# A change to a kernel

A Trainium2 kernel in raw Bass for eight cores. Each change is traced through the code before it is run; then its result is given, and at the end why.

## The inputs

From the reference program:

~~~python
D_MODEL = 1024
BATCH = 8
SEQ = 2048
DEPTH = 1
GRID_W = 64
CTX_LEN = 256
MLSTM_HEADS = 4
MLSTM_DH = 128
MLSTM_W = MLSTM_HEADS * MLSTM_DH
MLSTM_CHUNK = 64
QK_CONV = 3
N_GATES = 4 * MLSTM_HEADS
ATTN_HEADS = 8
KV_HEADS = 2
ATTN_DH = 64
ATTN_W = ATTN_HEADS * ATTN_DH
KV_W = KV_HEADS * ATTN_DH
GQA_GROUP = ATTN_HEADS // KV_HEADS
WINDOW = 128
ATTN_BLOCK = 128
ROPE_BASE = 10000.0
ROPE_AXIS_PAIRS = ATTN_DH // 4
MIX_W = MLSTM_W + ATTN_W
IN_SPLITS = (2 * MLSTM_W, 3 * MLSTM_W, 4 * MLSTM_W, 4 * MLSTM_W + N_GATES,
             4 * MLSTM_W + N_GATES + ATTN_W, 4 * MLSTM_W + N_GATES + ATTN_W + KV_W)
IN_COLS = 4 * MLSTM_W + N_GATES + ATTN_W + 2 * KV_W
D_FF = 2816
FFN_CONV = 3
EPS = 1e-6
def setup_inputs(seed: int = 0) -> dict:
    key = jax.random.key(seed)
    ks = jax.random.split(key, 20)
    nrm = lambda k, shape, s: jax.random.normal(k, shape, jnp.float32) * s
    f_bias = jnp.linspace(3.0, 6.0, MLSTM_HEADS, dtype=jnp.float32)
    zero_h = jnp.zeros((MLSTM_HEADS,), jnp.float32)
    gate_base = jnp.stack([zero_h, f_bias, zero_h, f_bias]).reshape(-1)
    return {
        'x': nrm(ks[0], (BATCH, SEQ, D_MODEL), 1.0),
        'c': nrm(ks[1], (BATCH, D_MODEL), 1.0),
        'ctx': nrm(ks[2], (BATCH, CTX_LEN, D_MODEL), 1.0),
        'c_ctx': nrm(ks[3], (D_MODEL,), 1.0),
        'w_ada': nrm(ks[4], (DEPTH, D_MODEL, 6 * D_MODEL), 0.5 * D_MODEL ** -0.5),
        'b_ada': nrm(ks[5], (DEPTH, 6 * D_MODEL), 0.02),
        'norm_mix': 1.0 + nrm(ks[6], (DEPTH, D_MODEL), 0.02),
        'norm_ffn': 1.0 + nrm(ks[7], (DEPTH, D_MODEL), 0.02),
        'w_in': nrm(ks[8], (DEPTH, D_MODEL, IN_COLS), D_MODEL ** -0.5),
        'gate_b': gate_base[None, :] + nrm(ks[9], (DEPTH, N_GATES), 0.1),
        'qk_conv_w': nrm(ks[10], (DEPTH, QK_CONV, 2 * MLSTM_W), QK_CONV ** -0.5),
        'qk_conv_b': nrm(ks[11], (DEPTH, 2 * MLSTM_W), 0.02),
        'mlstm_norm': 1.0 + nrm(ks[12], (DEPTH, MLSTM_W), 0.02),
        'attn_sink': nrm(ks[13], (DEPTH, ATTN_HEADS), 0.5),
        'w_out': nrm(ks[14], (DEPTH, MIX_W, D_MODEL), MIX_W ** -0.5),
        'w_up': nrm(ks[15], (DEPTH, D_MODEL, 2 * D_FF), D_MODEL ** -0.5),
        'ffn_conv_w': nrm(ks[16], (DEPTH, FFN_CONV, D_FF), FFN_CONV ** -0.5),
        'ffn_conv_b': nrm(ks[17], (DEPTH, D_FF), 0.02),
        'w_down': nrm(ks[18], (DEPTH, D_FF, D_MODEL), D_FF ** -0.5),
        'final_norm': 1.0 + nrm(ks[19], (D_MODEL,), 0.02),
    }
~~~

## The kernel

This version passes the check below. Parts that the changes do not touch are left out, as marked.

~~~python
from contextlib import ExitStack
import numpy as np
import concourse.bass as bass
import concourse.mybir as mybir
from concourse.bass_utils import run_bass_kernel_spmd
F32 = mybir.dt.float32
BF16 = mybir.dt.bfloat16
U8 = mybir.dt.uint8
AF = mybir.ActivationFunctionType
ALU = mybir.AluOpType
AX = mybir.AxisListType
ENGS = ("pe", "act", "dve", "pool", "sp")
DT_SIZE = {F32: 4, BF16: 2}
D = 1024
L = 2048
NT = 16
CTXL = 256
NCT = 2
NTT = NT + NCT
KC = 8
DFF = 2816
NCG = 22
# ... lines 23 to 25 left out
ARENA = 207 * 1024
# ... lines 27 to 31 left out
    def take(self):
        return self.free.pop(0)
    def give(self, it):
        self.free.append(it)
class Req:
    def __init__(self, eng, needs=(), banks=0, rings=(), when=None):
        self.eng = eng
        self.needs = list(needs)
        self.banks = banks
        self.rings = list(rings)
        self.when = when
class KB:
    def __init__(self, n_dma_slots=16):
# ... lines 45 to 54 left out
        for q in ("sp", "act", "pool"):
            for i in range(self.nslots[q]):
                key = ("dma", q, i)
                self.sems[key] = self.es.enter_context(self.nc.semaphore("d_%s%d" % (q, i)))
                self.dma_slot_val[key] = 0
            self.dma_slot_next[q] = 0
        self.last_w = {}
# ... lines 62 to 64 left out
        self.arena = self.nc.alloc_sbuf_tensor("arena", [128, ARENA], U8)
# ... lines 66 to 69 left out
        self.dead = set()
        self.end_tokens = []
        self.efree = {e: 0.0 for e in ENGS}
# ... lines 73 to 78 stand in the diff
        size = int(np.prod(shape[1:])) * DT_SIZE[dt]
        start = at
        assert start % 4 == 0 and start + size <= ARENA, (name, start, size)
        old = [n for (n, s, e) in self.live if s < start + size and e > start and n != key]
        if old:
            self.alias.setdefault(key, set()).update(old)
        self.live.append((key, start, start + size))
        return self.nc.alloc_sbuf_tensor_at(name, list(shape), dt, offset=self.abase + start)
    def ps(self, name, shape, dt):
        return self.es.enter_context(self.nc.psum_tensor(name, list(shape), dt))
    def dram(self, name, shape, dt, kind):
        return self.nc.dram_tensor(name, list(shape), dt, kind=kind)
    def _alias_deps(self, name):
        s = self.alias_sum.get(name)
        if s is None:
            s = {}
            for on in self.alias[name]:
                self.dead.add(on)
                for k in self.keys_by_name.get(on, ()):
                    toks = list(self.readers.get(k, ()))
                    t = self.last_w.get(k)
# ... lines 100 to 106 left out
    def _deps(self, eng, reads, writes, psr=()):
# ... lines 108 to 130 left out
        wd = self.waited[eng]
# ... lines 132 to 152 left out
    def op(self, eng, fn, reads=(), writes=(), dur=0.2, accum=False):
        reads = list(reads)
        writes = list(writes)
        psr = [r for r in reads if isinstance(r, tuple) and r[0] == "ps"]
        waits, est = self._deps(eng, reads, [] if accum else writes, psr=psr)
        self.seq[eng] += 1
        tok = (eng, self.seq[eng])
        self.ops[eng].append((waits, fn, (eng, 1)))
        self._commit(tok, reads, writes)
        t0 = max(self.efree[eng], est + 0.06)
        self.efree[eng] = t0 + dur
        self.etime[tok] = t0 + dur + (0.2 if eng == "pe" else 0.04)
        return tok
    def dma(self, q, out, in_, reads=(), writes=(), kbytes=256, final=False):
        reads = list(reads)
        writes = list(writes)
        i = self.dma_slot_next[q]
        self.dma_slot_next[q] = (i + 1) % self.nslots[q]
        key = ("dma", q, i)
        waits, est = self._deps(q, reads, writes)
        pv = self.dma_slot_val[key]
        if pv > 0 and self.waited[q].get(key, 0) < pv:
            self.waited[q][key] = pv
            waits.append((key, pv))
        self.dma_slot_val[key] = pv + 16
        tok = (key, pv + 16)
        def fn(e, out=out, in_=in_):
            return e.dma_start(out=out, in_=in_)
        self.ops[q].append((waits, fn, (key, 16)))
        self._commit(tok, reads, writes)
        t0 = max(self.efree[q], est + 0.06)
        self.efree[q] = t0 + (0.95 if q == "pool" else 0.45)
        s = max(self.efree[q], self.dma_free[q])
        rate = 300.0 if s > 50.0 else 220.0 if q == "pool" else 120.0
        self.dma_free[q] = s + kbytes / rate
        self.etime[tok] = self.dma_free[q] + 2.0
        if final:
            self.end_tokens.append(tok)
        return tok
# ... lines 192 to 198 left out
    def est_key(self, k):
        t = self.last_w.get(k)
        e = self.etime.get(t, 0.0) if t is not None else 0.0
        for r in self.readers.get(k, ()):
            e = max(e, self.etime.get(r, 0.0))
        return e
    def _pairs(self):
        return [(b, b + 1) for b in range(0, 8, 2) if b in self.free_banks and b + 1 in self.free_banks]
    def _best_bank(self, n):
        f = self.free_banks
# ... lines 209 to 215 stand in the diff
        for b in bs:
            self.free_banks.remove(b)
        return bs[0]
    def give(self, b, n=1):
        for i in range(n):
            assert b + i not in self.free_banks
            self.free_banks.append(b + i)
    def start_of(self, rq):
        if rq.when is not None and not rq.when():
            return None
        for r in rq.rings:
# ... lines 227 to 229 left out
        for k in rq.needs:
            w = self.last_w.get(k)
            if w is None:
                return None
            t = max(t, self.etime.get(w, 0.0))
        if rq.banks:
            b = self._best_bank(rq.banks)
            if b is None:
                return None
            t = max(t, b[0])
# ... lines 240 to 246 stand in the diff
            if rq is not None:
                live.append([rank, g, rq])
        while live:
            best = None
            for s in live:
                t = self.start_of(s[2])
                if t is None:
                    continue
                c = (t + s[0], s[0])
                if best is None or c < best[0]:
                    best = (c, s)
            assert best is not None, ("stuck", [(s[0], s[2].eng, s[2].needs[:4], s[2].banks) for s in live][:12])
            s = best[1]
            rq = next(s[1], None)
            if rq is None:
                live.remove(s)
            else:
                s[2] = rq
# ... lines 265 to 300 left out
def t_dve(n):
    return 0.155 + n / 960.0
# ... lines 303 to 311 left out
def build():
    kb = KB()
# ... lines 314 to 332 left out
    wout_d = inp("w_out", [128, KC, D])
# ... lines 334 to 340 left out
    def ps1(b):
        return pp[b // 2][:, (b % 2) * 512:(b % 2) * 512 + 512]
    def ps2(b):
        return pp[b // 2][:, :]
    def psb(b):
        return pp[b // 2][:].bitcast(BF16)[:, (b % 2) * 1024:(b % 2) * 1024 + 1024]
    def PS(b):
        return ("ps", b)
# ... lines 349 to 354 left out
    cstf = A("cstf", [128, 4, 128], F32)
# ... lines 356 to 374 left out
    hxT = A("hxT", [128, KC, L], BF16)
    HXC_AT = top[0]
    hxTc = A("hxTc", [128, KC, CTXL], BF16)
# ... lines 378 to 393 left out
    gd = A("gd", [128, 3, NTT, 2, 4], F32)
# ... lines 395 to 398 left out
    R_AT = top[0]
    R_SZ = ARENA - R_AT
    tI, tU, tL, tO = 0, 1, 2, 3
    def blk(t):
        return TB_AT + t * TBS
    GAB_AT = blk(NT)
# ... lines 405 to 408 left out
    R3 = R2 + 8192
    R4 = R3 + 12288
# ... lines 411 to 415 left out
    NXN = 8
# ... lines 417 to 465 left out
    R_xnb = Ring([("xnb%d" % i) for i in range(NXN)])
    xof = {("xbuf%d" % i): xbuf[i] for i in range(4)}
    xnof = {("xnb%d" % i): xnb[i] for i in range(NXN)}
# ... lines 469 to 492 left out
    def norm_group(sis, xof_, ring, dst, t0, hkeys, sc_i, sh_i, pat, xd=None):
        xd = xn_of if xd is None else xd
        n = len(sis)
        per = 8 // n
        for c0_ in range(0, KC, per):
            if c0_ == 0:
                yield Req("pe", [("scsh", sc_i), ("scsh", sh_i), "identb"], banks=1, when=lambda: all(s_ in xd for s_ in sis))
            else:
                yield Req("pe", banks=1)
            yield from norm_bank(sis, xof_, dst, t0, hkeys, sc_i, sh_i, pat, xd, c0_, per, n)
        for s_ in sis:
            ring.give(xd[s_])
    def norm_bank(sis, xof_, dst, t0, hkeys, sc_i, sh_i, pat, xd, c0_, per, n):
# ... lines 506 to 519 left out
        for eng in ("act", "dve"):
            if eng not in last:
                continue
            yield Req(eng, [PS(b)])
# ... lines 524 to 530 stand in the diff
                    kb.op("act", lambda e, c=c, src=src, d_=d_: e.activation(d_, src, AF.Identity, bias=scsh[:, sh_i, c:c + 1], scale=scsh[:, sc_i, c:c + 1]),
                          reads=[PS(b), ("scsh", sc_i), ("scsh", sh_i)], writes=wk, dur=t_act(w, 2))
                else:
                    kb.op("dve", lambda e, c=c, src=src, d_=d_: e.tensor_scalar(d_, src, scsh[:, sc_i, c:c + 1], scsh[:, sh_i, c:c + 1], ALU.mult, ALU.add),
# ... lines 535 to 543 stand in the diff
            ins = None
            for j in range(nj):
                for k in range(KC):
                    ins = e.matmul(ps1(b)[:, j * 2:(j + 1) * 2], piece(k, j), sc2[:, k, :], start=(k == 0), stop=(k == KC - 1))
            return ins
        kb.op("pe", mm, reads=pkeys + ["sc2"], writes=[PS(b)], dur=0.03 * nj * KC)
        kb.op("dve", lambda e: e.tensor_tensor(modfm[:, q, j0:j0 + nj, :], ps1(b)[:, 0:2 * nj].rearrange("p (j c) -> p j c", c=2),
                                               badafm[:, q * 8 + j0:q * 8 + j0 + nj].unsqueeze(2).to_broadcast([128, nj, 2]), ALU.add),
              reads=[PS(b), "badafm"], writes=[("modfm", q, j0)])
        kb.give(b)
    def ada_first():
        for q in (1, 0):
            ks = ["wada0_%d" % (4 * q + i) for i in range(4)]
            yield Req("pe", ks + ["sc2", "badafm"], banks=1)
# ... lines 558 to 560 left out
        kb.op("dve", lambda e: e.scalar_tensor_tensor(scsh[:, 2, :], modfm[:, 1, :, 1], 1.0, nm, ALU.add, ALU.mult),
              reads=M1 + ["vecs"], writes=[("scsh", 2)])
        kb.op("dve", lambda e: e.tensor_copy(scsh[:, 3, :], modfm[:, 0, :, 1]), reads=M0, writes=[("scsh", 3)])
        kb.op("dve", lambda e: e.scalar_tensor_tensor(scsh[:, 0, :], modfm[:, 1, :, 0], 1.0, nm, ALU.add, ALU.mult),
              reads=M1 + ["vecs"], writes=[("scsh", 0)])
        kb.op("dve", lambda e: e.tensor_copy(scsh[:, 1, :], modfm[:, 0, :, 0]), reads=M0, writes=[("scsh", 1)])
    def hx_of(ti):
        if ti < NCT:
            return (lambda k: hxTc[:, k, ti * 128:(ti + 1) * 128]), HXC(ti)
        t = ti - NCT
        return (lambda k: hxT[:, k, t * 128:(t + 1) * 128]), HX(t)
    def mm8(b, lhs, rhs, n, reads, c0=0):
        def mm(e):
            ins = None
            for k in range(KC):
                ins = e.matmul(ps1(b)[:, c0:c0 + n], lhs(k), rhs(k), start=(k == 0), stop=(k == KC - 1))
            return ins
        kb.op("pe", mm, reads=reads, writes=[PS(b)], dur=t_pe(n, KC))
# ... lines 579 to 592 left out
    def kvg_tile(ti, i2):
# ... lines 594 to 608 left out
        yield Req("pe", ["krb%d" % i2], banks=1)
# ... lines 610 to 616 left out
        kb.made.add(("kv", ti))
    def qa_tile(t, i2):
        lhs, hk_ = hx_of(t + NCT)
        yield Req("pe", hk_ + ["wqa", "ropet", "identb"], banks=1)
# ... lines 621 to 623 left out
        rope(ps1(b), 8, t, qrb[i2][:], PS(b), "qrb%d" % i2, rt1[i2], rt2[i2], "rt1_%d" % i2, "rt2_%d" % i2)
        kb.give(b)
        yield Req("pe", ["qrb%d" % i2], banks=1)
# ... lines 627 to 629 left out
        kb.op("act", lambda e: e.copy(ya[t][:], psb(b2)[:, 0:512].rearrange("p (g t) -> p g t", g=4)),
              reads=[PS(b2)], writes=["ya%d" % t], dur=0.6)
        kb.give(b2)
        kb.made.add(("qa", t))
    def lane(tiles, fn, *more):
        for t in tiles:
            yield from fn(t, *more)
    W0 = ["wada0_%d" % i for i in range(8)]
    PAT = ["act", "dve", "dve", "act", "dve", "dve", "act", "dve"]
    xgate = {0: [W0[4]], 1: [W0[6]], 2: [W0[7]], 3: [W0[0]], 4: [W0[2]]}
    sig = []
    for ci in range(NCT):
# ... lines 642 to 651 stand in the diff
        yield Req("sp", [W0[6]])
        kb.dma("sp", ropet[:], rope_d, reads=[W0[6]], writes=["ropet"], kbytes=1024)
        yield Req("pool", [W0[7]])
        kb.dma("pool", wkvg[:], wkvg_d, reads=[W0[7]], writes=["wkvg"], kbytes=1114)
        kb.op("pool", lambda e: e.memset(va1[:, :, :, 64:65], 1.0), writes=[("va1", "ones")])
        yield Req("pool", [W0[2]])
        kb.dma("pool", wqa[:], wqa_d, reads=[W0[2]], writes=["wqa"], kbytes=2048)
        yield Req("sp", [W0[3]])
        later_consts()
    sig.append((0.0, consts1()))
    sig.append((0.0, ada_first()))
    for i in range(2):
        sig.append((0.3, lane(range(i, NTT, 2), kvg_tile, i)))
        sig.append((0.6, lane(range(i, NT, 2), qa_tile, i)))
    qT = kb.sb("qT", [128, 4, L], BF16, QK_AT)
    kT = kb.sb("kT", [128, 4, L], BF16, QK_AT + 16384)
    wv = kb.sb("wv", [128, KC, 512], BF16, R2)
    wo = kb.sb("wo", [128, KC, 512], BF16, R0)
    NAD = 3
    adst = [kb.sb("adst%d" % i, [128, KC, 256], BF16, R3 + 4096 * i) for i in range(NAD)]
    v1c = [kb.sb("v1c%d" % i, [128, 4, 129], BF16, V1C_AT + 1056 * i) for i in range(NCT)]
    Cst = kb.sb("Cst", [128, 2, 4, 129], F32, Cst_at)
    v1 = [kb.sb("v1_%d" % t, [128, 4, 129], BF16, blk(t)) for t in range(NT)]
    og = [kb.sb("og%d" % t, [128, 512], BF16, blk(t) + 1056) for t in range(NT)]
    c0 = [kb.sb("c0_%d" % t, [128, 4, 129], BF16, blk(t) + 2080) for t in range(NT)]
    def V1(ti):
        return v1c[ti] if ti < NCT else v1[ti - NCT]
    def V1K(ti):
        return "v1c%d" % ti if ti < NCT else "v1_%d" % (ti - NCT)
    R_acc = Ring(["acc%d" % i for i in range(NAC)])
    R_wq = Ring(["wq%d" % i for i in range(NWQ)])
    bufof = {}
# ... lines 684 to 707 left out
    def conv_piece(j, g):
# ... lines 709 to 744 left out
        if g >= 0:
            dst, dk = (qT if j < 4 else kT)[:, jj, o0:o1], ("qT" if j < 4 else "kT", jj, g)
        else:
            dst, dk = kTc[:, jj, :], ("kTc", jj)
# ... lines 749 to 755 left out
    def ada_quarter(q, qu):
        yield Req("pool", rings=[R_ad])
        a = R_ad.take()
        buf = bufof[a]
        kb.dma("pool", buf[:], wada_d[q][:, :, qu * 256:(qu + 1) * 256], writes=[a], kbytes=1024)
        yield Req("pe", [a], banks=1)
# ... lines 762 to 764 left out
    def ada_rest(i):
        yield Req("pool", when=lambda: all(s_ in xn_of for s_ in range(NTT)))
        for n in range(i, len(QUARTERS), NAD):
            yield from ada_quarter(*QUARTERS[n])
    def ada_last():
# ... lines 770 to 772 left out
        kb.op("dve", lambda e: e.scalar_tensor_tensor(scsh[:, 4, :], modfm[:, 4, :, 0], 1.0, nf, ALU.add, ALU.mult),
              reads=M4 + ["vecs"], writes=[("scsh", 4)])
        kb.op("dve", lambda e: e.tensor_copy(scsh[:, 5, :], modfm[:, 3, :, 0]), reads=M3, writes=[("scsh", 5)])
    sig.append((0.1, load_wq()))
    for i in range(5):
        sig.append((1.5, conv_lane()))
    for i in range(NAD):
        sig.append((0.3, ada_rest(i)))
    sig.append((0.3, ada_last()))
    kb.run(sig)
    kb.op("dve", lambda e: e.tensor_scalar(gainh[:], gainh[:], 0.5, None, ALU.mult), reads=["gainh"], writes=["gainh"], dur=0.5)
    def spread(q, dst, dkey, diag, gkey):
        M = [("modfm", q, j) for j in (0, 2, 4, 6)]
        yield Req("dve", M + ["cstf"])
# ... lines 787 to 802 stand in the diff
        kb.op("act", lambda e, d_=d_: e.activation(lfs[:, :, d_, :], gview[:, :, 1 + 2 * d_, :], AF.Exp, scale=-1.0),
              reads=GS, writes=[("lfs", d_)])
    kb.op("act", lambda e: e.activation(lfs[:], lfs[:], AF.Ln, bias=1.0), reads=[("lfs", 0), ("lfs", 1)], writes=[("lfs", 0), ("lfs", 1)])
    bg = kb.take()
    def mmg(e):
        e.matmul(ps1(bg)[:, 0:72], cstf[:, tU, :], lfs[:, :, 0, :], start=True, stop=True)
        e.matmul(ps1(bg)[:, 72:144], cstf[:, tL, :], lfs[:, :, 1, :], start=True, stop=True)
        return e.matmul(ps1(bg)[:, 144:288], cstf[:, tO, :], lfs[:], start=True, stop=True)
    kb.op("pe", mmg, reads=["cstf", ("lfs", 0), ("lfs", 1)], writes=[PS(bg)])
    for d_ in range(2):
        cum = ps1(bg)[:, 72 * d_:72 * (d_ + 1)].rearrange("p (t h) -> p t h", h=4)
        kb.op("act", lambda e, d_=d_, cum=cum: e.activation(gd[:, 0, :, d_, :], cum, AF.Exp, bias=-LNK),
              reads=[PS(bg)], writes=[("gd", 0, d_)])
        kb.op("dve", lambda e, d_=d_, cum=cum: e.tensor_tensor(tmpc[:, :, d_, :], cum, gview[:, :, 2 * d_, :], ALU.add),
              reads=[PS(bg)] + GS, writes=[("tmpc", d_)])
    kb.op("act", lambda e: e.activation(gd[:, 1, :, :, :], tmpc[:], AF.Exp), reads=[("tmpc", 0), ("tmpc", 1)], writes=[("gd", 1)])
    kb.op("act", lambda e: e.activation(gd[:, 2, :, :, :], ps1(bg)[:, 144:288].rearrange("p (t d h) -> p t d h", d=2, h=4), AF.Exp, scale=-1.0),
          reads=[PS(bg)], writes=[("gd", 2)])
    kb.give(bg)
    kb.op("act", lambda e: e.activation(esink[:], esink[:], AF.Exp), reads=["esink"], writes=["esink"])
    kb.op("pool", lambda e: e.memset(Cst[:], 0.0), writes=[("Cst", 0), ("Cst", 1)], dur=1.0)
    for ti in range(NTT):
        kb.op("pool", lambda e, ti=ti: e.memset(V1(ti)[:, :, 128:129], 1.0), writes=[(V1K(ti), "ones")], dur=0.1)
# ... lines 826 to 832 stand in the diff
        bufof["pT%d" % i] = t
    for nm_, lst in (("rt", rt), ("yat", yat), ("ktm", ktm), ("vwb", vwb)):
        for i, t in enumerate(lst):
            bufof["%s%d" % (nm_, i)] = t
    R_pT = Ring(["pT%d" % i for i in range(len(pT))])
    R_rt = Ring(["rt0", "rt1"])
    R_yat = Ring(["yat0", "yat1"])
    R_ktm = Ring(["ktm%d" % i for i in range(len(ktm))])
    R_vw = Ring(["vwb0", "vwb1"])
    def proj_v(ti):
        lhs, hk_ = hx_of(ti)
        yield Req("pe", hk_ + ["wv"], banks=1)
        b = kb.take()
        mm8(b, lhs, lambda k: wv[:, k, :], 512, hk_ + ["wv"])
# ... lines 847 to 852 stand in the diff
        b = kb.take()
        rk = R_rt.take()
        mm8(b, lhs, lambda k: wo[:, k, :], 512, hk_ + ["wo"])
        yield Req("act", [PS(b)])
        kb.op("act", lambda e: e.activation(bufof[rk][:], ps1(b), AF.Tanh, scale=0.5), reads=[PS(b)], writes=[rk], dur=t_act(512))
        kb.give(b)
        yield Req("dve", [rk, "gainh"])
# ... lines 860 to 865 stand in the diff
        t = ti - NCT
        return (lambda h: kT[:, h, t * 128:(t + 1) * 128]), qkeys("kT", t)
    def make_ktm(ti, kk, eng):
        kf, kkeys = k_of(ti)
        b = kb.take()
        def tr(e):
            ins = None
            for h in range(4):
                ins = e.transpose(psb(b)[:, h * 128:(h + 1) * 128], kf(h), identb[:])
            return ins
        kb.op("pe", tr, reads=kkeys + ["identb"], writes=[PS(b)], dur=t_pe(128, 4))
        yield Req(eng, [PS(b)])
        src = psb(b)[:, 0:512].rearrange("p (h d) -> p h d", h=4)
        if eng == "act":
            kb.op("act", lambda e: e.copy(bufof[kk][:], src), reads=[PS(b)], writes=[kk], dur=0.62)
        else:
            kb.op("dve", lambda e: e.tensor_copy(bufof[kk][:], src), reads=[PS(b)], writes=[kk], dur=0.6)
        kb.give(b)
    def make_vw(ti, d_, vk):
        kb.op("pool", lambda e: e.tensor_tensor(bufof[vk][:], V1(ti)[:], gd[:, 1, ti, d_, :].unsqueeze(2).to_broadcast([128, 4, 129]), ALU.mult),
              reads=[V1K(ti), (V1K(ti), "ones"), ("gd", 1)], writes=[vk], dur=1.05)
    def pairv(b, w):
        return ps2(b).rearrange("p (b x) -> p b x", b=2)[:, :, 0:w]
    def state_mm(ti, d_, kk, vk):
        b = kb.take(2)
        def mm(e):
            ins = None
            for h in range(4):
                c = (h // 2) * 512 + (h % 2) * 129
                ins = e.matmul(ps2(b)[:, c:c + 129], bufof[kk][:, h, :], bufof[vk][:, h, :], start=True, stop=True)
            return ins
        kb.op("pe", mm, reads=[kk, vk], writes=[PS(b), PS(b + 1)], dur=t_pe(129, 4))
        return b
    def state_add(ti, d_, b, eng="dve"):
        cs = Cst[:, d_, :, :]
        kb.op("dve", lambda e: e.tensor_tensor(cs.rearrange("p (b h) e -> p b (h e)", b=2), pairv(b, 258),
                                               cs.rearrange("p (b h) e -> p b (h e)", b=2), ALU.add),
              reads=[PS(b), PS(b + 1), ("Cst", d_)], writes=[("Cst", d_)], dur=t_dve(516))
        kb.give(b, 2)
        if eng != "dve":
# ... lines 906 to 922 stand in the diff
        yield Req("dve", [PS(b), PS(b + 1)])
        yield from state_add(ti, d_, b)
        nxt = ti - NCT + 1
        if d_ == 0 and nxt >= 0:
            kb.op("dve", lambda e: e.tensor_copy(c0[nxt][:], Cst[:, 0, :, :]), reads=[("Cst", 0)], writes=["c0_%d" % nxt], dur=0.47)
        elif d_ == 1 and ti == 0:
            kb.op("dve", lambda e: e.tensor_copy(Cbf[:], Cst[:, 1, :, :]), reads=[("Cst", 1)], writes=["Cbf"], dur=0.47)
    def attn_tile(T):
        ti = T + NCT
# ... lines 932 to 934 left out
        if T < NT - 1:
# ... lines 936 to 939 left out
        for kblk, mi in kbs:
            yield Req("pe", [("kaT", kblk), qk_], banks=2, rings=[R_pT])
# ... lines 942 to 944 left out
            def mm(e, b=b, kblk=kblk):
                ins = None
                for hk in range(2):
                    ins = e.matmul(ps2(b)[:, hk * 512:(hk + 1) * 512], kaT[64 * hk:64 * hk + 64, kblk * 128:(kblk + 1) * 128],
                                   ya[T][64 * hk:64 * hk + 64, :, :], start=True, stop=True)
                return ins
            kb.op("pe", mm, reads=[("kaT", kblk), qk_], writes=[PS(b), PS(b + 1)], dur=0.25)
            yield Req("act", [PS(b), PS(b + 1)])
            kb.op("act", lambda e, b=b, pk=pk: e.activation(bufof[pk][:].rearrange("p a c -> p (a c)"), ps2(b), AF.Exp, scale=0.125),
# ... lines 954 to 964 left out
        def pv(e):
            ins = None
            for hk in range(2):
                for g in range(4):
                    for i, (pk, kblk) in enumerate(slots):
                        ins = e.matmul(ps2(bo)[:, hk * 512 + g * 65:hk * 512 + (g + 1) * 65], bufof[pk][:, hk, g * 128:(g + 1) * 128],
# ... lines 971 to 980 left out
        kb.op("dve", lambda e: e.tensor_tensor(dn, pv4[:, :, :, 64], esink[:].rearrange("p (b g) -> p b g", b=2), ALU.add),
              reads=[PS(bo), PS(bo + 1), "esink"], writes=[("fsm", fi, 0), ("fsm", fi, 1)])
        kb.op("dve", lambda e: e.reciprocal(dn, dn), reads=[("fsm", fi, 0), ("fsm", fi, 1)], writes=[("fsm", fi, 0), ("fsm", fi, 1)])
        kb.op("dve", lambda e: e.tensor_tensor(yt[:].rearrange("p (b g d) -> p b g d", b=2, g=4), pv4[:, :, :, 0:64],
                                               dn.unsqueeze(3).to_broadcast([128, 2, 4, 64]), ALU.mult),
              reads=[PS(bo), PS(bo + 1), ("fsm", fi, 0), ("fsm", fi, 1)], writes=[yk], dur=t_dve(512))
        fs_free.append(fi)
        kb.give(bo, 2)
        yield Req("pe", [yk], banks=1)
# ... lines 990 to 993 left out
        kb.op("dve", lambda e: e.tensor_copy(ya[T][:], psb(bt_)[:, 0:512].rearrange("p (g t) -> p g t", g=4)),
              reads=[PS(bt_)], writes=["ya%d" % T], dur=0.6)
        kb.give(bt_)
# ... lines 997 to 1010 stand in the diff
    r += 8192
    hsq = kb.sb("hsq", [128, 4, 128], F32, r)
# ... lines 1013 to 1015 left out
    assert r <= ARENA, (r, ARENA)
# ... lines 1017 to 1030 left out
    x1 = [kb.sb("x1_%d" % t, [128, D], F32, blk(t + 1)) for t in range(NT)]
    for nm_, lst in (("xb3_", xb3), ("xn3_", xn3), ("hsum", hsum), ("ktmb", ktm), ("sTm", sTm), ("vwc", vwb), ("yt", yt), ("ymT", ymT)):
        for i, t in enumerate(lst):
            bufof["%s%d" % (nm_, i)] = t
    R_xb = Ring(["xb3_0", "xb3_1"])
    R_xn = Ring(["xn3_%d" % i for i in range(4)])
    R_hs = Ring(["hsum0", "hsum1"])
    R_ktm = Ring(["ktmb0", "ktmb1"])
    R_sT = Ring(["sTm0", "sTm1"])
    R_vw = Ring(["vwc%d" % i for i in range(4)])
    R_yt = Ring(["yt0"])
# ... lines 1042 to 1056 stand in the diff
        fa = fsm[:, fi, 0:1, :].rearrange("p a (b h) -> p (a b) h", b=2)
        fb = fsm[:, fi, 1:2, :].rearrange("p a (b h) -> p (a b) h", b=2)
        kb.op("dve", lambda e: e.tensor_tensor(fa, den, gd[:, 0, ti, d_, :].rearrange("p (b h) -> p b h", b=2), ALU.max),
              reads=[PS(b), PS(b + 1), ("gd", 0, d_)], writes=[("fsm", fi, 0)])
        kb.op("dve", lambda e: e.scalar_tensor_tensor(fb, den, -1.0, fa, ALU.mult, ALU.max),
              reads=[PS(b), PS(b + 1), ("fsm", fi, 0)], writes=[("fsm", fi, 1)])
        kb.op("dve", lambda e: e.reciprocal(fsm[:, fi, 1, :], fsm[:, fi, 1, :]), reads=[("fsm", fi, 1)], writes=[("fsm", fi, 1)])
    def mm_h(b, T, d_, sk, vk, cf, ckey):
        def mm(e):
            ins = None
            for h in range(4):
                c = (h // 2) * 512 + (h % 2) * 129
                o = ps2(b)[:, c:c + 129]
                e.matmul(o, bufof[sk][:, d_, h, :], bufof[vk][:, h, :], start=True, stop=False)
                ins = e.matmul(o, qT[:, h, T * 128:(T + 1) * 128], cf[:, h, :], start=False, stop=True)
            return ins
        kb.op("pe", mm, reads=[sk, vk, ckey] + qkeys("qT", T), writes=[PS(b), PS(b + 1)], dur=t_pe(129, 8))
    def hcol(b, h):
        c = (h // 2) * 512 + (h % 2) * 129
        return ps2(b)[:, c:c + 128]
    def mlstm_tile(T):
        ti = T + NCT
        yield Req("pool", [V1K(ti), ("gd", 1)], rings=[R_vw])
        vb = R_vw.take()
        make_vw(ti, 1, vb)
        if T > 0:
            yield Req("pe", qkeys("kT", T), banks=1, rings=[R_ktm])
            kk = R_ktm.take()
            yield from make_ktm(ti, kk, "act")
        yield Req("pe", qkeys("kT", T) + qkeys("qT", T), banks=1, rings=[R_sT])
# ... lines 1087 to 1158 left out
        transposes(bufof[yk], [(yk, h) for h in range(4)], 4, b)
# ... lines 1160 to 1166 left out
    def load_xb():
        for T in range(NT - 1, -1, -1):
            yield Req("sp", rings=[R_xb])
            xk = R_xb.take()
            kb.dma("sp", bufof[xk][:], x_v[T], writes=[xk], kbytes=512)
            xb_of[T] = xk
    xb_of = {}
    def out_tile(T):
        yield Req("pe", WOK + ["ya%d" % T], banks=2, when=lambda: T in ym_of and all(k in kb.made for k in WOK))
        b = kb.take(2)
        mk = ym_of[T]
        for half in range(2):
# ... lines 1179 to 1181 left out
            mm8(b + half, lhs, lambda k, half=half: wout[:, k, half * 512:(half + 1) * 512], 512, WOK + [mk, "ya%d" % T])
        R_ym.give(mk)
        kb.made.add(("om", T))
        yield Req("dve", [PS(b), PS(b + 1)], when=lambda: T in xb_of and (T == NT - 1 or ("om", T + 1) in kb.made))
        xk = xb_of[T]
        kb.op("dve", lambda e, b=b: e.tensor_tensor(x1[T][:], ps2(b), bufof[xk][:], ALU.add),
              reads=[PS(b), PS(b + 1), xk], writes=[("x1_%d" % T, 0), ("x1_%d" % T, 1)], dur=t_dve(1024))
# ... lines 1189 to 1191 left out
        yield Req("act", X1K, rings=[R_xn])
        nk = R_xn.take()
        xn = bufof[nk]
        si = NTT + T
# ... lines 1196 to 1198 left out
        yield Req("act", [("stat1", si)])
        kb.op("act", lambda e: e.activation(xn[:], x1[T][:], AF.Copy, scale=stat[:, 1, si:si + 1]),
              reads=X1K + [("stat1", si)], writes=[nk], dur=t_act(1024, 1, False))
# ... lines 1202 to 1210 stand in the diff
    for T in range(NT - 2, -1, -2):
        st.append((0.3, norm2(T)))
    kb.run(st)
    NGT = 8
    gT = [kb.sb("gT%d" % i, [128, L], BF16, QK_AT + 4096 * i) for i in range(NGT)]
    r = R_AT
    NF = 4
    NWD = 9
    wdb = [kb.sb("wdb%d" % i, [128, D], BF16, r + 2048 * i) for i in range(NWD)]
# ... lines 1220 to 1226 left out
    assert r + 4096 <= ARENA, (r + 4096, ARENA)
    r += 4096
    wub = [kb.sb("wub%d" % i, [128, KC, 256], BF16, a) for i, a in enumerate(wub_at)]
    fnb = kb.sb("fnb", [128, D], F32, KA_AT + 4096)
    gfbc = kb.sb("gfbc", [128, D], F32, Cst_at)
    assert r + 4096 <= ARENA, (r, ARENA)
    diag = kb.sb("diag2", [128, D], F32, r)
    sqf = kb.sb("sqf", [128, D], BF16, r)
    r += 2048
    assert r <= ARENA, (r, ARENA)
    for nm_, lst in (("wub", wub), ("fac", fac), ("fth", fth), ("wdb", wdb)):
        for i, t in enumerate(lst):
            bufof["%s%d" % (nm_, i)] = t
    for i, t in enumerate(gT):
# ... lines 1241 to 1246 left out
    GROUPS = [(0, 6), (6, 12), (12, 17), (17, 22)]
    grp_of = {c: gi for gi, (a, b) in enumerate(GROUPS) for c in range(a, b)}
    wub_of = {}
# ... lines 1250 to 1256 stand in the diff
            yield Req("pool", rings=[R_wub])
# ... lines 1258 to 1273 stand in the diff
    up = [(c, g) for c in range(GROUPS[-1][0]) for g in (range(NG) if c else range(NG - 1, -1, -1))]
    up += [(c, g) for g in range(NG) for c in range(*GROUPS[-1])]
    upleft = {c: NG for c in range(NCG)}
# ... lines 1277 to 1279 left out
    def up_lane():
        while up:
            yield from up_piece(*up.pop(0))
    def up_piece(c, g):
# ... lines 1284 to 1287 left out
        def ready():
            if c not in wub_of or not all(("H2", t) in kb.made for t in tiles_of(g)):
                return False
            return c in gt_of or len(R_gT.free) > 0
        yield Req("pe", hs, banks=1, rings=[R_fac], when=ready)
# ... lines 1293 to 1296 left out
        wk = wub_of[c]
        w = bufof[wk]
# ... lines 1299 to 1301 left out
        mm8(ba, lambda k: w[:, k, 0:128], lambda k: hxT[:, k, i0:i1], i1 - i0, [wk] + hs)
        yield Req("act", [PS(ba)])
        kb.op("act", lambda e: e.activation(ac[:, 0:m], ps1(ba)[:, o0 - i0:o1 - i0], AF.Identity,
                                            bias=ffcw[:, c, 3:4], scale=ffcw[:, c, 1:2]),
              reads=[PS(ba), "ffcw"], writes=[ak], dur=t_act(m, 2))
        yield Req("pe", hs, banks=1)
# ... lines 1308 to 1337 left out
    def down_tile(gi, T):
# ... lines 1339 to 1347 left out
        if T == NT - 1:
            for c in range(c0_, c1_):
                R_wdb.give(wdb_of[c])
# ... lines 1351 to 1353 left out
    def down_half(gi, T, half, gs):
        c0_, c1_ = GROUPS[gi]
        b = kb.take()
        ws = [wdb_of[c] for c in range(c0_, c1_)]
        gk = [gt_of[c] for c in range(c0_, c1_)]
        def mm(e):
            ins = None
            for i, c in enumerate(range(c0_, c1_)):
                ins = e.matmul(ps1(b), bufof[gk[i]][:, T * 128:(T + 1) * 128], bufof[ws[i]][:, half * 512:(half + 1) * 512],
                               start=(i == 0), stop=(c == c1_ - 1))
            return ins
        kb.op("pe", mm, reads=[(k, g) for k in gk for g in gs] + ws, writes=[PS(b)], dur=t_pe(512, c1_ - c0_))
        xs = x1[T][:, half * 512:(half + 1) * 512]
        kb.op("dve", lambda e: e.tensor_tensor(xs, ps1(b), xs, ALU.add),
              reads=[PS(b), ("x1_%d" % T, half)], writes=[("x1_%d" % T, half)], dur=t_dve(512))
        kb.give(b)
    tail = []
    def fin_tile(T):
        si = NTT + NT + T
# ... lines 1373 to 1378 left out
        kb.op("dve", lambda e: e.scalar_tensor_tensor(x1[T][:], x1[T][:], stat[:, 1, si:si + 1], fnb[:], ALU.mult, ALU.mult),
              reads=X1K + [("stat1", si), "fnb"], writes=X1K, dur=1.28)
        yield Req("sp", X1K)
        kb.dma("sp", out_v[T], x1[T][:], reads=X1K, kbytes=512, final=True)
    def fin_lane(i):
# ... lines 1384 to 1390 stand in the diff
    st.append((0.2, fin_lane(0)))
    st.append((0.2, fin_lane(1)))
    kb.run(st)
# ... lines 1394 to 1400 left out
def _rope_table():
# ... lines 1402 to 1411 left out
    return np.ascontiguousarray(tab.reshape(NT, 128, 2, 64).transpose(1, 0, 2, 3)).astype(np.float32)
# ... lines 1413 to 1423 left out
def _kp(w):
    return np.ascontiguousarray(w.reshape(KC, 128, -1).transpose(1, 0, 2))
# ... lines 1426 to 1474 left out
~~~

## The check

Each version is built for the chip and then run in the instruction-level simulator with its race detector on. The run must end, and the outputs must be finite and agree with the reference within bounds. A version can fail by a data race, a semaphore race, a deadlock, NaN or inf, wrong values, a read of memory that it has not written, or a refusal by the build. The simulator fills memory that was never written with NaN and refuses most reads of bytes that still belong to an earlier tile. The race detector takes semaphore waits and drains, with what follows from them, as order. Queue order serves between TensorE's matmuls and transposes, except in the row-tile case below; on another engine it does not order a compute instruction's write after an earlier compute instruction's read, whatever the distance. It also counts as data races, when nothing orders them, two engines on one PSUM bank and 32-partition quadrant, reads included; two matmuls from different row tiles of one tiling mode into one bank and quadrant; and two Pool instructions in which different Q7 cores both read or both write the same 16 partitions, the cores being counted from each operand's start partition. A wait on an engine's compute instruction covers its earlier compute instructions. Most reads of SBUF or PSUM bytes last written under another tensor's name are refused, padding included.

## Change 1, to the kernel above

~~~diff
--- before.py
+++ after.py
@@ -73,6 +73,7 @@
         self.etime = {}
         self.dma_free = {"sp": 0.0, "pool": 0.0, "act": 0.0}
         self.free_banks = list(range(8))
+        self.singles = list(range(8))
         self.made = set()
     def sb(self, name, shape, dt, at, key=None):
         key = key or name
@@ -209,7 +210,7 @@
         if n == 2:
             c = [(max(self.est_key(("ps", a)), self.est_key(("ps", b))), (a, b)) for a, b in self._pairs()]
         else:
-            c = [(self.est_key(("ps", b)) + (0.3 if (b ^ 1) in f else 0.0), (b,)) for b in f]
+            c = [(self.est_key(("ps", b)) + (0.3 if (b ^ 1) in f else 0.0), (b,)) for b in f if b in self.singles]
         return min(c) if c else None
     def take(self, n=1):
         bs = self._best_bank(n)[1]
@@ -240,7 +241,8 @@
         for r in rq.rings:
             t = max(t, self.est_key(r.free[0]))
         return max(self.efree[rq.eng], t + 0.06)
-    def run(self, streams):
+    def run(self, streams, singles=range(8)):
+        self.singles = list(singles)
         live = []
         for rank, g in streams:
             rq = next(g, None)
@@ -524,7 +526,7 @@
             for c in range(c0_, c0_ + per):
                 if pat[c] != eng:
                     continue
-                wk = [(k, c) for k in hkeys]
+                wk = [k + (c,) for k in hkeys]
                 src = psb(b)[:, (c - c0_) * w:(c - c0_ + 1) * w]
                 d_ = dst[:, c, t0:t0 + w]
                 if eng == "act":
@@ -535,9 +537,9 @@
                           reads=[PS(b), ("scsh", sc_i), ("scsh", sh_i)], writes=wk, dur=t_stt(w))
         kb.give(b)
     def HX(t):
-        return [("hx%d" % t, c) for c in range(KC)]
+        return [("hxT", t, c) for c in range(KC)]
     def HXC(t):
-        return [("hxc%d" % t, c) for c in range(KC)]
+        return [("hxTc", t, c) for c in range(KC)]
     def fm_mm(q, j0, nj, piece, pkeys):
         b = kb.take()
         def mm(e):
@@ -642,10 +644,10 @@
         sig.append((0.05 * ci, norm_tile(ctx_v[ci], ci, [])))
     for t in range(NT):
         sig.append((0.05 * (t + 2), norm_tile(x_v[t], NCT + t, xgate.get(t, [W0[3]]))))
-    sig.append((0.0, norm_group([0, 1], xnof, R_xnb, hxTc, 0, ["hxc0", "hxc1"], 2, 3, PAT)))
+    sig.append((0.0, norm_group([0, 1], xnof, R_xnb, hxTc, 0, [("hxTc", 0), ("hxTc", 1)], 2, 3, PAT)))
     for t0_, n_ in ((0, 2), (2, 2), (4, 4), (8, 4), (12, 4)):
         sig.append((0.02 * t0_, norm_group([NCT + t0_ + i for i in range(n_)], xnof, R_xnb, hxT, t0_ * 128,
-                                           ["hx%d" % (t0_ + i) for i in range(n_)], 0, 1, PAT)))
+                                           [("hxT", t0_ + i) for i in range(n_)], 0, 1, PAT)))
     def consts1():
         yield Req("sp", ["vecs"])
         late_consts()
@@ -787,16 +789,17 @@
         kb.op("dve", lambda e: e.tensor_tensor(diag[:].rearrange("p (c n) -> p c n", c=8), cstf[:, tI, :].unsqueeze(1).to_broadcast([128, 8, 128]),
                                                modfm[:, q, :, 0:1].to_broadcast([128, 8, 128]), ALU.mult),
               reads=M + ["cstf"], writes=[gkey], dur=t_dve(1024))
-        yield Req("pe", [gkey], banks=2)
-        b = kb.take(2)
-        def mm(e):
-            e.matmul(ps1(b), cstf[:, tO, :], diag[:, 0:512], start=True, stop=True)
-            return e.matmul(ps1(b + 1), cstf[:, tO, :], diag[:, 512:1024], start=True, stop=True)
-        kb.op("pe", mm, reads=["cstf", gkey], writes=[PS(b), PS(b + 1)], dur=2.0)
-        yield Req("act", [PS(b), PS(b + 1)])
-        kb.op("act", lambda e: e.copy(dst[:], ps2(b)), reads=[PS(b), PS(b + 1)], writes=[dkey], dur=1.05)
-        kb.give(b, 2)
+        for i in range(2):
+            yield Req("pe", [gkey], banks=1)
+            yield from spread_half(dst, dkey, diag, gkey, i)
         kb.made.add(dkey)
+    def spread_half(dst, dkey, diag, gkey, i):
+        b = kb.take()
+        kb.op("pe", lambda e: e.matmul(ps1(b), cstf[:, tO, :], diag[:, i * 512:(i + 1) * 512], start=True, stop=True),
+              reads=["cstf", gkey], writes=[PS(b)], dur=1.0)
+        yield Req("act", [PS(b)])
+        kb.op("act", lambda e: e.copy(dst[:, i * 512:(i + 1) * 512], ps1(b)), reads=[PS(b)], writes=[(dkey, i)], dur=0.6)
+        kb.give(b)
     gview = gsb[:, :, :].rearrange("p t (g h) -> p t g h", g=4)
     GS = [("gsb", ti) for ti in range(NTT)]
     for d_ in range(2):
@@ -826,7 +829,12 @@
     rt = [kb.sb("rt%d" % i, [128, 512], F32, R1 + 2048 * i) for i in range(2)]
     yat = [kb.sb("yat%d" % i, [128, 512], BF16, R4 + 1024 * i) for i in range(2)]
     assert R4 + 2048 <= ARENA
-    pT = [kb.sb("pT%d" % i, [128, 2, 512], BF16, a) for i, a in enumerate([R3 + 2048 * i for i in range(6)] + [GAB_AT, GAB_AT + 2048])]
+    diag = kb.sb("diag", [128, D], F32, R3)
+    pT_at = [R3 + 2048 * i for i in range(6)] + [R4 + 2048]
+    while pT_at[-1] + 4096 <= ARENA:
+        pT_at.append(pT_at[-1] + 2048)
+    pT = [kb.sb("pT%d" % i, [128, 2, 512], BF16, a) for i, a in enumerate(pT_at)]
+    gabc = kb.sb("gabc", [128, D], F32, GAB_AT)
     ktm = [kb.sb("ktm%d" % i, [128, 4, 128], BF16, HXC_AT + 1024 * i) for i in range(1)]
     vwb = [kb.sb("vwb%d" % i, [128, 4, 129], BF16, HXC_AT + 1024 + 1056 * i) for i in range(2)]
     for i, t in enumerate(pT):
@@ -847,6 +855,7 @@
         kb.op("dve", lambda e: e.tensor_copy(V1(ti)[:, :, 0:128], ps1(b).rearrange("p (h d) -> p h d", h=4)),
               reads=[PS(b)], writes=[V1K(ti)], dur=t_dve(512))
         kb.give(b)
+        pdone.add(ti)
     def proj_o(t):
         lhs, hk_ = hx_of(t + NCT)
         yield Req("pe", hk_ + ["wo"], banks=1, rings=[R_rt])
@@ -860,6 +869,7 @@
         kb.op("dve", lambda e: e.scalar_tensor_tensor(og[t][:], bufof[rk][:], 1.0, gainh[:], ALU.add, ALU.mult),
               reads=[rk, "gainh"], writes=["og%d" % t], dur=t_dve(512))
         R_rt.give(rk)
+        pdone.add(("o", t))
     def k_of(ti):
         if ti < NCT:
             return (lambda h: kTc[:, h, ti * 128:(ti + 1) * 128]), [("kTc", h) for h in range(4)]
@@ -906,17 +916,27 @@
             yield Req(eng, [("Cst", d_)])
         kb.op(eng, lambda e: e.tensor_tensor(cs, cs, gd[:, 2, ti, d_, :].unsqueeze(2).to_broadcast([128, 4, 129]), ALU.mult),
               reads=[("Cst", d_), ("gd", 2)], writes=[("Cst", d_)], dur=t_dve(516) if eng == "dve" else 1.2)
+    CH = [(1, 1), (0, 1)] + [(ti, 0) for ti in range(0, NTT - 1)]
+    vw_q = {}
+    kt_q = {}
+    def chain_vw():
+        for n, (ti, d_) in enumerate(CH):
+            yield Req("pool", [V1K(ti), ("gd", 1)], rings=[R_vw], when=lambda: 0 in pdone and 1 in pdone)
+            vk = R_vw.take()
+            make_vw(ti, d_, vk)
+            vw_q[n] = vk
+    def chain_kt():
+        for n, (ti, d_) in enumerate(CH):
+            yield Req("pe", k_of(ti)[1], banks=1, rings=[R_ktm], when=lambda: 0 in pdone and 1 in pdone)
+            kk = R_ktm.take()
+            yield from make_ktm(ti, kk, "dve")
+            kt_q[n] = kk
     def chain():
-        for ti, d_ in [(1, 1), (0, 1)] + [(ti, 0) for ti in range(0, NTT - 1)]:
-            yield from chain_step(ti, d_)
-    def chain_step(ti, d_):
-        yield Req("pool", [V1K(ti), ("gd", 1)], rings=[R_vw])
-        vk = R_vw.take()
-        make_vw(ti, d_, vk)
-        yield Req("pe", k_of(ti)[1], banks=1, rings=[R_ktm])
-        kk = R_ktm.take()
-        yield from make_ktm(ti, kk, "dve")
-        yield Req("pe", [kk, vk], banks=2)
+        for n, (ti, d_) in enumerate(CH):
+            yield from chain_step(n, ti, d_)
+    def chain_step(n, ti, d_):
+        yield Req("pe", banks=2, when=lambda: n in vw_q and n in kt_q)
+        vk, kk = vw_q[n], kt_q[n]
         b = state_mm(ti, d_, kk, vk)
         R_ktm.give(kk)
         R_vw.give(vk)
@@ -997,14 +1017,22 @@
     fs_free = list(range(NFS))
     def fs_take():
         return fs_free.pop(0)
-    st = [(0.2, chain()), (0.0, lane(range(0, NT, 2), attn_tile)), (0.0, lane(range(1, NT, 2), attn_tile)),
+    wout = kb.sb("wout", [128, KC, D], BF16, R_AT)
+    pdone = set()
+    def load_wout():
+        for k2 in range(4):
+            yield Req("pool", when=lambda: len(pdone) == NTT + NT)
+            kb.dma("pool", wout[:, 2 * k2:2 * k2 + 2, :], wout_d[:, 2 * k2:2 * k2 + 2, :], writes=[("wout", 2 * k2), ("wout", 2 * k2 + 1)], kbytes=1024)
+        for k in range(KC):
+            yield Req("dve", [("wout", k), ("gabc", 0), ("gabc", 1)])
+            kb.op("dve", lambda e, k=k: e.tensor_tensor(wout[:, k, :], wout[:, k, :], gabc[:], ALU.mult),
+                  reads=[("wout", k), ("gabc", 0), ("gabc", 1)], writes=[("wout", k)], dur=t_dve(1024))
+            kb.made.add(("wout", k))
+    kb.run([(0.0, spread(2, gabc, "gabc", diag, "diag"))])
+    st = [(1.0, load_wout()), (-1.0, chain()), (-0.5, chain_vw()), (-0.5, chain_kt()), (0.0, lane(range(0, NT, 2), attn_tile)), (0.0, lane(range(1, NT, 2), attn_tile)),
           (0.5, lane(range(NTT), proj_v)), (0.6, lane(range(NT), proj_o))]
     kb.run(st)
-    r = R_AT
-    gabc = kb.sb("gabc", [128, D], F32, GAB_AT)
-    diag = kb.sb("diag", [128, D], F32, R_AT + 24576)
-    wout = kb.sb("wout", [128, KC, D], BF16, r)
-    r += 16384
+    r = R_AT + 16384
     xb3 = [kb.sb("xb3_%d" % i, [128, D], F32, r + 4096 * i) for i in range(2)]
     r += 8192
     xn3 = [kb.sb("xn3_%d" % i, [128, D], BF16, r + 2048 * i) for i in range(4)]
@@ -1042,15 +1070,6 @@
     R_ym = Ring(["ymT0", "ymT1", "ymT2"])
     su_done = set()
     ym_of = {}
-    def load_wout():
-        for k2 in range(4):
-            yield Req("pool")
-            kb.dma("pool", wout[:, 2 * k2:2 * k2 + 2, :], wout_d[:, 2 * k2:2 * k2 + 2, :], writes=[("wout", 2 * k2), ("wout", 2 * k2 + 1)], kbytes=1024)
-        for k in range(KC):
-            yield Req("pool", [("wout", k), "gabc"])
-            kb.op("pool", lambda e, k=k: e.tensor_tensor(wout[:, k, :], wout[:, k, :], gabc[:], ALU.mult),
-                  reads=[("wout", k), "gabc"], writes=[("wout", k)], dur=2.2)
-            kb.made.add(("wout", k))
     def smalls(b, ti, d_, fi):
         p4 = pairv(b, 258).rearrange("p b (h e) -> p b h e", e=129)
         den = p4[:, :, :, 128]
@@ -1202,9 +1221,9 @@
         xn2_of[si] = nk
     xn2_of = {}
     def norm2(T):
-        yield from norm_group([NTT + T, NTT + T + 1], bufof, R_xn, hxT, T * 128, ["hx%d" % T, "hx%d" % (T + 1)], 4, 5, PAT, xn2_of)
+        yield from norm_group([NTT + T, NTT + T + 1], bufof, R_xn, hxT, T * 128, [("hxT", T), ("hxT", T + 1)], 4, 5, PAT, xn2_of)
         kb.made.update([("H2", T), ("H2", T + 1)])
-    st = [(0.0, load_wout()), (0.2, load_xb()), (0.0, spread(2, gabc, "gabc", diag, "diag"))]
+    st = [(0.2, load_xb())]
     for i in range(2):
         st.append((0.0, lane(range(NT - 1 - i, -1, -2), mlstm_tile)))
         st.append((0.4, lane(range(NT - 1 - i, -1, -2), out_tile)))
@@ -1250,7 +1269,7 @@
     wdb_of = {}
     g_done = set()
     d_done = set()
-    GF = ["gfbc"]
+    GF = [("gfbc", 0), ("gfbc", 1)]
     gt_of = {}
     def load_up():
         for c in range(NCG):
@@ -1258,16 +1277,20 @@
             w = R_wub.take()
             kb.dma("pool", bufof[w][:], wup_d[c], writes=[w], kbytes=1024)
             wub_of[c] = w
+    wl_of = {}
     def load_down():
         for c in range(NCG):
             yield Req("pool", rings=[R_wdb], when=lambda: c in wub_of)
             w = R_wdb.take()
             kb.dma("pool", bufof[w][:], wdn_d[c], writes=[w], kbytes=512)
-            yield Req("pool", [w] + GF)
-            scale_wd(bufof[w], w)
-            wdb_of[c] = w
+            wl_of[c] = w
+    def scale_down():
+        for c in range(NCG):
+            yield Req("pool", GF, when=lambda: c in wl_of and kb.etime[kb.last_w[wl_of[c]]] < kb.efree["pool"] + 4.0)
+            scale_wd(bufof[wl_of[c]], wl_of[c])
+            wdb_of[c] = wl_of[c]
     def scale_wd(wd, w):
-        kb.op("pool", lambda e: e.tensor_tensor(wd[:], wd[:], gfbc[:], ALU.mult), reads=[w] + GF, writes=[w], dur=2.25)
+        kb.op("pool", lambda e: e.tensor_tensor(wd[:], wd[:], gfbc[:], ALU.mult), reads=[w] + GF, writes=[w], dur=2.2)
     def load_fn():
         yield Req("sp")
         kb.dma("sp", fnb[:], fnorm_d, writes=["fnb"], kbytes=512)
@@ -1384,7 +1407,7 @@
         for n in range(i, NT, 2):
             yield Req("act", when=lambda: len(tail) > n)
             yield from tail[n]
-    st = [(0.0, load_up()), (0.2, load_down()), (0.1, spread(5, gfbc, "gfbc", diag, "diag2")), (0.3, load_fn())]
+    st = [(0.0, load_up()), (0.2, load_down()), (0.2, scale_down()), (0.1, spread(5, gfbc, "gfbc", diag, "diag2")), (0.3, load_fn())]
     for i in range(4):
         st.append((0.0, up_lane()))
     st.append((0.5, down_lane()))
~~~

### Trace

**Step 1, the hunks in order.**
- `singles`: a list in `KB`; `_best_bank` filters single banks by it; `run` resets it, default `range(8)`.
- Keys of the normalised activations become `("hxT", t, c)` and `("hxTc", t, c)` in `norm_bank`, `HX`, `HXC` and three callers.
- `spread` works in two halves, one bank each, with keys `(dkey, 0)` and `(dkey, 1)`.
- `diag` moves to R3. The pT slots 6 and 7 leave GAB_AT for `R4 + 2048` onward. `gabc` is allocated in phase 2.
- `pdone` is filled by both projections.
- The chain is split into `chain_vw`, `chain_kt` and `chain`.
- `wout` is allocated, loaded and scaled in phase 2, now on DVE. `spread(2, ...)` runs alone first.
- Phase 3 loses `load_wout` and that spread.
- `GF` has two keys. `load_down` is split, and `scale_down` has a time condition.

**Step 2, banks.** All `run` calls shown use the default, so `b in self.singles` holds for banks 0 to 7. The `bg = kb.take()` between runs sees the same list. The filter changes nothing.

**Step 3, keys.** A former key such as "hxc0" had the name "hxc0", while the tensor is named "hxTc". `sb` records aliases by tensor name, so ktm and vwb over HXC_AT had no recorded link to readers of "hxc0". Now `("hxT", t0_ + i)` plus `(c,)` equals what `HX` returns, and all three `norm_group` calls pass tuples. The new consequence is that hxTc, marked dead at the first use of ktm or vwb, is now the name that these keys carry. Could `proj_v(0)` or `proj_v(1)` read it afterwards? Both new chain generators require `0 in pdone and 1 in pdone`, and `pdone.add(ti)` follows the issue of that matmul and copy. The convolutions and gates that read hxTc ended in the first `kb.run(sig)`. The alias summary then contains every hxTc reader. vwb ends at 1024 + 2112 = 3136 bytes, inside hxTc's 4096.

**Step 4, the spread.** Each half yields one bank request and takes one bank. The matmul is [128,128] by [128,512] fp32, 2048 bytes, exactly one bank, and ACT copies it to SBUF. `fn` gets `b` from a local and `i` from an argument of one call of `spread_half`, so there is no late binding. The modfm keys for q=2 were needed by the same routine in phase 3 and are written by the ada streams in the first run. diag at R3 covers adst0, an older live tensor, so it inherits its matmul reads.

**Step 5, pT over diag.** pT0 and pT1 cover R3 to R3+4096. `diag` is allocated before them, and its spread finishes issuing in its own run, so both PE reads are in the summary when pT0 is first written. pT6 starts at R4+2048, where yat ends, so those do not overlap. Does it fit? The first such address is unguarded except by the assert in `sb`; the loop adds an entry only when 4096 bytes remain past the last start, which ends the new entry inside ARENA. R4's value depends on left-out lines, so no total can be formed.

**Step 6, number of pT slots.** There are at least 7 instead of 8. Two attention lanes accumulate slots before the PV matmul. With three blocks each, 6 suffice; if context blocks are added, five each would need 9 to exclude hold-and-wait. `kbs` is built in left-out lines, and the length of pT depends on unseen sizes. This is a residual doubt only.

**Step 7, wout in phase 2.** It covers R_AT to +16384, over wo and projection storage. The DMA requires `len(pdone) == NTT + NT`, 34. `proj_v` contributes 0..17, 18 entries; `proj_o` contributes ("o",0)..("o",15), 16 entries. The sum is 34, and the last add comes after the last og op. The first `wout` access then summarises all readers of wo, wv and rt, so the pool DMA waits for them. The scale for k=0 reads `("wout",0)` and both gabc halves, both operands in SBUF, output bf16 in place: a legal DVE operation. k=7 is the last, and `made` gets the tuple that `out_tile` looks up in WOK. Phase 3's first buffer is at R_AT+16384, clear of wout.

**Step 8, gabc's bytes.** gabc is 4096 bytes at GAB_AT = blk(16). The chain's writes to the blocks end with c0_15, and `nxt` is at most 15, so nothing of the chain enters it.

**Step 9, the chain.** CH has 2 + 17 = 19 entries. Trip 0 is (1,1): `vw_q[0]` and `kt_q[0]` are filled, then `state_mm` reads both keys, and the rings get them back. ktm has one slot: `chain_kt` for n=1 waits until `R_ktm.give(kk)` of n=0, which needs only vwb and two banks. vwb has two slots, consumed in the same order. Middle n=9 is (7,0), last n=18 is (16,0); the order of Cst updates is unchanged because `chain` alone issues them. A step holding two banks waits only on DVE, so no cycle arises.

**Step 10, the time condition.** Can `etime < efree["pool"] + 4.0` stay false forever? Issuing one 512 KB load on a free queue gives etime = efree + 1.71 + 2.0 = efree + 3.71, which passes. At the start, several wub loads (3.41 each) stand ahead, and c=0 may fail at first. Yet up lanes keep using wub, and `load_up` goes on, lifting pool efree to PE times; gT has 8 slots, so columns 0..7 run without any down. Thereafter each scale adds 2.2 against 1.71 per load. Group ends return 6, 6 and 5 slots: loads 9..14, 15..20, then 21 alone. Six loads after a fresh wub load: first etime about 7.1 against 5.7 + 4. Load 21 alone would fail only if a wub load were just before it. The last group interleaves five columns, so wub needs at least five slots, and the load of wub 21 follows up column 16 at the latest, while wdb 21 follows group 2's sixteen down tiles, tens of microseconds later. The condition opens.

**Step 11, the rest of phase 4.** `wl_of[c]` is set only after its DMA, so last_w and etime exist. A slot is reloaded only after the down tiles give it back, which needs `wdb_of[c]`, set after the scale; no reload can overtake a scale. diag2 shares bytes with sqf. sqf is used in final norms, after down tiles, which need both gfbc halves and so both matmuls issued.

**Step 12, weighing.** No failing line was found. The riskiest new access is the wout DMA over wo, wv and rt while phase 2 still runs; `len(pdone) == NTT + NT` and the alias summary close it. Remaining doubts are the pT slot count and unseen users of the old key names. The forecast is a pass.

Verdict before the run: it passes the check (chance of passing: 82 in 100).

### Result

The version passed the check.

## Why change 1 passed

A near version failed with a data race:

~~~text
RaceCondition: Single-core race (core 0)
READ(hxTc_62) without proper synchronization with prior op WRITE(ktm0_204) which is DVE instruction #286, but this READ is only synchronized with DVE instructions through #285.
Prior Instruction I-10041 : DVE TensorCopy out=[dt.bfloat16@ktm0_204_set:[[512, 128], [1, 512]]] in=[dt.bfloat16@pp1_set:[[2048, 128], [1, 512]]]  update:S[s_dve]++1
Current Instruction I-1886 :  PE Matmult out=[dt.float32@pp1_set+512:[[1024, 128], [1, 512]]] in=[dt.bfloat16@wv_133_set:[[4096, 128], [1, 512]], dt.bfloat16@hxTc_62_set:[[2048, 128], [1, 128]]] start_tensor_calc=True stop_tensor_calc=False tile_size=(128, 128) tile_position=(0, 0) 
~~~

From that version to this one (the hunks that bear on the fault; one other is left out):

~~~diff
--- before.py
+++ after.py
@@ -527,5 +527,5 @@
                 if pat[c] != eng:
                     continue
-                wk = [(k, c) for k in hkeys]
+                wk = [k + (c,) for k in hkeys]
                 src = psb(b)[:, (c - c0_) * w:(c - c0_ + 1) * w]
                 d_ = dst[:, c, t0:t0 + w]
@@ -538,7 +538,7 @@
         kb.give(b)
     def HX(t):
-        return [("hx%d" % t, c) for c in range(KC)]
+        return [("hxT", t, c) for c in range(KC)]
     def HXC(t):
-        return [("hxc%d" % t, c) for c in range(KC)]
+        return [("hxTc", t, c) for c in range(KC)]
     def fm_mm(q, j0, nj, piece, pkeys):
         b = kb.take()
@@ -645,8 +645,8 @@
     for t in range(NT):
         sig.append((0.05 * (t + 2), norm_tile(x_v[t], NCT + t, xgate.get(t, [W0[3]]))))
-    sig.append((0.0, norm_group([0, 1], xnof, R_xnb, hxTc, 0, ["hxc0", "hxc1"], 2, 3, PAT)))
+    sig.append((0.0, norm_group([0, 1], xnof, R_xnb, hxTc, 0, [("hxTc", 0), ("hxTc", 1)], 2, 3, PAT)))
     for t0_, n_ in ((0, 2), (2, 2), (4, 4), (8, 4), (12, 4)):
         sig.append((0.02 * t0_, norm_group([NCT + t0_ + i for i in range(n_)], xnof, R_xnb, hxT, t0_ * 128,
-                                           ["hx%d" % (t0_ + i) for i in range(n_)], 0, 1, PAT)))
+                                           [("hxT", t0_ + i) for i in range(n_)], 0, 1, PAT)))
     def consts1():
         yield Req("sp", ["vecs"])
@@ -922,5 +922,5 @@
     def chain_vw():
         for n, (ti, d_) in enumerate(CH):
-            yield Req("pool", [V1K(ti), ("gd", 1)], rings=[R_vw])
+            yield Req("pool", [V1K(ti), ("gd", 1)], rings=[R_vw], when=lambda: 0 in pdone and 1 in pdone)
             vk = R_vw.take()
             make_vw(ti, d_, vk)
@@ -928,5 +928,5 @@
     def chain_kt():
         for n, (ti, d_) in enumerate(CH):
-            yield Req("pe", k_of(ti)[1], banks=1, rings=[R_ktm])
+            yield Req("pe", k_of(ti)[1], banks=1, rings=[R_ktm], when=lambda: 0 in pdone and 1 in pdone)
             kk = R_ktm.take()
             yield from make_ktm(ti, kk, "dve")
~~~

The place that could most easily break is the context activations in `hxTc`. `ktm` (at `HXC_AT`) and `vwb` (at `HXC_AT + 1024`) lie on its bytes. `proj_v` for `ti` 0 and 1 still reads it through `hx_of`.

Splitting the chain removed an ordering. Before the change, `chain_step` first asked for `V1K(ti)`, and only then for the bank and `ktm`. The first entry `(1, 1)` therefore waited until `proj_v(1)`, and in its lane `proj_v(0)`, had been issued. Without its `when`, the new `chain_kt` needs only the keys `k_of(ti)[1]`, a bank and a `ktm` slot, so it could run first.

The line that keeps this right is `when=lambda: 0 in pdone and 1 in pdone`, since `pdone.add(ti)` follows the projection's matmul and copy. The new keys `("hxTc", t, c)` carry the tensor's name, so the alias summary can order the reused bytes behind those reads. That lookup is partly in left-out lines.

The near version lacks both. Its message names a DVE copy into `ktm0_204` (#286) and I-1886, a PE matmul of `hxTc_62` with `wv_133`, which is the `proj_v` read of a context tile. No wait covers #286. Ordering that pair alone would leave the projection reading `ktm`'s bytes. The deciding rule, that unordered accesses to the same bytes race when at least one of them is a write, comes from the check and the message.

On a chip. No chip run of this version is shown, and a pass in the simulator leaves that open.

The trace in hindsight. Step 3 decided it: it asked whether `proj_v(0)` or `proj_v(1)` reads `hxTc` after reuse, and closed it with the `pdone` guard and the key names.

Step 3 is false in one number: "vwb ends at 1024 + 2112 = 3136". The second `vwb` starts at 2080 and holds 1032 bytes, so it ends at 3112, still inside 4096.

Steps 5, 6, 7, 10 and 11 rested partly on left-out lines: `R4`'s value, `kbs`, what lies under `wout`, the `wub` count and the uses of `sqf`. The pass settles, for this build, the doubts over `pT` slots, the time condition in `scale_down` and remaining users of the old keys. Step 12 ranked the `wout` load as riskiest, whereas the near run failed at `hxTc`.

To carry over. When a sequential generator is split into independent ones, list what each removed request waited for, and check that the first write into a reused buffer still follows every read of the old tensor, with dependency keys that carry that tensor's name.
